# A change to a kernel

A Trainium2 kernel in raw Bass. Each change is traced through the code before it is run; then its result is given, and at the end why.

## The inputs

From the reference program:

~~~python
D_MODEL = 1024
BATCH = 1
SEQ = 256
DEPTH = 2
N_MIXERS = 3
D_FF = 2816
N_SUB = 3
EPS = 1e-6
A_HEADS = 8
A_DK = D_MODEL // A_HEADS
A_DV = D_MODEL // A_HEADS
A_CHUNK = 64
B_HEADS = 8
B_DH = D_MODEL // (2 * B_HEADS)
B_ROT = B_DH // 4
ROPE_THETA = 500000.0
Q_BLOCK = 128
C_WIDTH = 3
N_A = (DEPTH + 2) // N_MIXERS
N_B = (DEPTH + 1) // N_MIXERS
N_C = DEPTH // N_MIXERS
HEAD_DIM = 64
NSA_HEADS = 8
NSA_KV_GROUPS = 2
NSA_HPG = NSA_HEADS // NSA_KV_GROUPS
NSA_WIDTH = NSA_HEADS * HEAD_DIM
KV_WIDTH = NSA_KV_GROUPS * HEAD_DIM
CMP_BLOCK = 32
CMP_STRIDE = 16
CMP_HIDDEN = 128
SEL_BLOCK = 64
SEL_TOPK = 16
WINDOW = 512
GM_GROUPS = 8
GM_CHUNK = 128
GM_WIDTH = GM_GROUPS * HEAD_DIM
N_BRANCH = 2
ROPE_THETA_2 = 10000.0
NEG = -1e30
FORCE = 1e4
IN_SIZES = [NSA_WIDTH, 6 * KV_WIDTH, 3 * NSA_HEADS, 2 * GM_WIDTH, D_MODEL, D_MODEL]
IN_WIDTH = sum(IN_SIZES)
IN_SPLITS = np.cumsum(IN_SIZES)[:-1].tolist()
_drawn_inputs = setup_inputs
def setup_inputs(seed=0):
    out = dict(first_inputs(seed))
    for name, value in second_inputs(seed + 1).items():
        if name != "x":
            out[name + "_2"] = value
    return out
def setup_inputs(seed=0):
    import zlib
    import numpy as np
    out = dict(_drawn_inputs(seed))
    spreads = {}
    factors = {'a_onorm': 4.339,
     'b_qk_g': 5.111,
     'b_subln': 54.256,
     'cmp_pe_2': 52.242,
     'gm_ln_g_2': 61.268,
     'gm_ln_b_2': 69.567,
     'gm_bs_2': 46.308,
     'cmp_w1_2': 3.975,
     'cmp_w2_2': 3.597,
     'ffn_w_in_2': 3.253,
     'ffn_w_out_2': 3.278}
    for name, (base, spread) in spreads.items():
        noise = np.random.default_rng([zlib.crc32(name.encode()), seed]).standard_normal(out[name].shape)
        drawn = base * np.exp(spread * noise) if base else spread * noise
        out[name] = __import__('jax').numpy.asarray(drawn.astype(out[name].dtype))
    for name, factor in factors.items():
        out[name] = (out[name] * factor).astype(out[name].dtype)
    return out
~~~

## The kernel

This version passes the check below. Parts that the changes do not touch are left out, as marked.

~~~python
import math
from contextlib import ExitStack
import concourse.bass as bass
from concourse import mybir
F32 = mybir.dt.float32
F32R = mybir.dt.float32r
I32 = mybir.dt.int32
ACT = mybir.ActivationFunctionType
ALU = mybir.AluOpType
AX = mybir.AxisListType.X
P = 128
S = 256
NT = S // P
D = 1024
ND = D // P
# ... lines 16 to 19 left out
RING = 3
ADA_RING = 2
START_RING = 5
ARENA = 13312
MODS = 9 * ND
EPS = 1e-6
NEG = -1e30
NCMP = (S - 32) // 16 + 1
LAMBDA_INIT = 0.8 - 0.6 * math.exp(-0.3)
TWO_PI = 2.0 * math.pi
PI_A = 6.28125
PI_B = math.floor((TWO_PI - PI_A) * 2 ** 19) / 2 ** 19
PI_C = TWO_PI - PI_A - PI_B
C_ID = 0
# ... lines 34 to 42 stand in the diff
C_SIN = C_COS + NT * 32
C_CCOS = C_SIN + NT * 32
C_CSIN = C_CCOS + 32
C_FREQ = C_CSIN + 32
C_END = C_FREQ + 16
N_CONST = 2
# ... lines 49 to 55 stand in the diff
PIECES_C = (whole((512, 0)) + whole((1024,), 280) + whole((1816, 1304, 2328, 2840, 3352, 3864))
            + [(k0, C_IN + h * 512, 512) for h in range(2) for k0 in (0, 4)]
            + [(k0, C_OUT + h * 512, 512) for k0 in (0, 4) for h in range(2)])
class Tally:
    def __init__(self, **credits):
        self.n, self.i, self.per = dict(credits), None, {}
    def next(self, sem, by=1):
        name = label(sem)
        self.n[name] = self.n.get(name, 0) + by
        per = self.per.get(name, 0) if self.i is not None else 0
        return self.i * per + self.n[name] if per else self.n[name]
    def enter(self, i, per):
        self.i, self.per, self.before = i, {label(s): k for s, k in per}, dict(self.n)
# ... lines 69 to 76 left out
def bc(ap, shape):
    return ap.broadcast_to(shape)
def build(nc, T, out, upto=99):
    with ExitStack() as ctx:
        def sb(name, shape, dt=F32):
            return ctx.enter_context(nc.sbuf_tensor(name, shape, dt))
        def sem(name):
            return ctx.enter_context(nc.semaphore(name))
        PY = ctx.enter_context(nc.psum_tensor("PY", [P, 4, 512], F32))
        GU = ctx.enter_context(nc.psum_tensor("GU", [P, 2, 512], F32))
        TM = ctx.enter_context(nc.psum_tensor("TM", [P, 2, 512], F32))
# ... lines 88 to 94 left out
        xH = sb("xH", [P, ND, S], F32R)
        xL = sb("xL", [P, ND, S], F32R)
# ... lines 97 to 102 left out
        cst = sb("cst", [P, C_END])
        M = sb("M", [P, ARENA])
# ... lines 105 to 110 left out
        vb = sb("vb", [P, P])
# ... lines 112 to 128 left out
        modf = M[:, 0:2 * D].rearrange("p (t d s) -> p t d s", t=NT, d=ND)
        diag = M[:, 2 * D:2 * D + NT * P].rearrange("p (t s) -> p t s", t=NT)
        start_ = [M[:, ARENA - (n + 1) * PIECE:ARENA - n * PIECE] for n in range(START_RING)]
        PT = PY[:, :, :].rearrange("p (t b) (d s) -> p t (b d) s", t=NT, s=P)
        xH2 = xH[:, :, :].rearrange("p (b d) s -> p b (d s)", d=2)
# ... lines 134 to 145 stand in the diff
        vB = M[:, 6 * D:8 * D].rearrange("p (t n) -> p t n", t=NT)
        p_ = [M[:, n * D:(n + 1) * D].rearrange("p (m s) -> p m s", s=S) for n in (8, 9)]
        a_ = [M[:, (20 + n) * 512:(21 + n) * 512].rearrange("p (h s) -> p h s", s=S) for n in range(2)]
        aT = [M[:, (22 + n) * 512:(23 + n) * 512] for n in range(2)]
        rot = M[:, 24 * 512:25 * 512].rearrange("p (n t g d) -> p n t g d", n=4, t=NT, g=8)
        on_ = [M[:, n * D:(n + 1) * D] for n in range(NT)]
# ... lines 152 to 187 left out
        st8 = sb("st8", [P, 4, 32])
        GUf = GU[:, :, :].rearrange("p b n -> p (b n)")
        PAf = PY[:, 0:2, :].rearrange("p b n -> p (b n)")
        PBf = PY[:, 2:4, :].rearrange("p b n -> p (b n)")
        TMf = TM[:, :, :].rearrange("p b n -> p (b n)")
# ... lines 193 to 196 left out
        s_raw = [sem(f"s_raw{i}") for i in range(RING)]
        s_high = sem("s_high")
        s_split = sem("s_split")
        s_eaten = sem("s_eaten")
# ... lines 201 to 220 left out
        s_xh = sem("s_xh")
        s_xl = sem("s_xl")
# ... lines 223 to 230 left out
        s_ht = sem("s_ht")
        s_hh = sem("s_hh")
        s_hl = sem("s_hl")
        s_out = sem("s_out")
        s_readA = sem("s_readA")
# ... lines 236 to 244 stand in the diff
        s_o = sem("s_o")
        s_sq = sem("s_sq")
        s_hvar = sem("s_hvar")
        s_hsd = sem("s_hsd")
# ... lines 249 to 273 left out
        s_on = sem("s_on")
        s_ot = sem("s_ot")
        ADA_FIRST = 4
        MIXER_CHUNKS = (14, 15)
# ... lines 278 to 287 left out
        def _(sp):
            t = Tally()
            def load(src, words=PIECE):
                slot = t.next("piece") % RING
                sp.wait_ge(s_split, t.next(s_split))
                for g in range(2):
                    half = slice(g * words // 2, (g + 1) * words // 2)
                    sp.dma_start(raw[:, slot, half], src[:, half]).then_inc(s_raw[slot], 16)
# ... lines 296 to 315 left out
            def load_spatial(i):
                sp.dma_start(ws_, T["gm_ws"][i].rearrange("t (g s) -> t g s", s=P)).then_inc(s_gm, 16)
                for k, name in enumerate(("gm_ln_g_2", "gm_ln_b_2")):
                    sp.dma_start(ln_[:, k, :], T[name][i].unsqueeze(0).broadcast_to([P, 512])).then_inc(s_gm, 16)
# ... lines 320 to 328 stand in the diff
                        load_compression(l - 2)
                    if l > 1 and n == 7:
# ... lines 331 to 339 stand in the diff
                if n > START_RING:
                    sp.wait_ge(s_startfree, n - START_RING)
                sp.dma_start(start_[slot], T["ada_t"][2 * c + q]).then_inc(s_start[slot], 16)
            def load_cond(k):
                sp.dma_start(cond[:, :], T["cond"][k:k + 1, :].broadcast_to([P, D])).then_inc(s_cond, 16)
            def load_ada(c, q):
                v = T["ada_t"].rearrange("(c q) p n -> q p c n", q=2)
                slot = t.next("ada") % ADA_RING
                sp.wait_ge(s_adafree, t.next(s_adafree))
                sp.dma_start(ada[:, slot, :], v[q, :, bass.ds(c, 1), :].rearrange("p c n -> p (c n)")
                             ).then_inc(s_ada[slot], 16)
            def late_constants():
                sp.dma_start(cst[:, P:C_END], T["table"][:, P:C_END]).then_inc(s_late, 16)
# ... lines 353 to 393 left out
            sp.dma_start(ident, T["table"][:, C_ID:C_ID + P]).then_inc(s_const, 16)
# ... lines 395 to 418 left out
        def _(act):
            t = Tally(done=RING)
            def cut(words=PIECE, early=0):
                slot, to = t.next("piece") % RING, t.next("weights") % RING
                act.wait_ge(s_raw[slot], t.next(s_raw[slot], 32))
                act.wait_ge(s_eaten, t.next(s_eaten) - early)
                act.activation(wH[:, to, 0:words], raw[:, slot, 0:words], ACT.Copy).then_inc(s_high, 1)
# ... lines 426 to 430 left out
            def root_table():
                act.activation(st[:, 7:8], ones[:, :], ACT.Sqrt)
# ... lines 433 to 446 left out
            def norm(l, j, before):
# ... lines 448 to 451 left out
                for i in range(NT):
# ... lines 453 to 461 left out
                    def modulate(b):
                        for d in (2 * b, 2 * b + 1):
                            ins = act.activation(modf[:, i, d, :], PT[:, i, d, :], ACT.Identity,
                                                 bias=mod[:, m + d:m + d + 1], scale=scl[:, d:d + 1])
# ... lines 466 to 484 left out
            def hidden_high():
                act.wait_ge(s_ht, t.next(s_ht))
                act.activation(hH[:, :, :].rearrange("p f s -> p (f s)"), TM[:, 0, :], ACT.Copy).then_inc(s_hh, 1)
            def silu_tile(i):
                if i == 0:
                    act.wait_ge(s_up, t.next(s_up))
                else:
                    act.wait_ge(s_eaten, t.next("done", 2))
                act.activation(sh[:, 0, i, :], GU[:, i, 0:CF], ACT.Silu).then_inc(s_silu, 1)
            def high_tile(i):
                act.wait_ge(s_ht, t.next(s_ht))
                toks = slice(i * P, (i + 1) * P)
                act.activation(hHt[:, :, :] if i else hH[:, :, toks],
                               TM[:, 0, :].rearrange("p (f s) -> p f s", f=2)[:, :, toks], ACT.Copy).then_inc(s_hh, 1)
            def ffn(l, j, before):
# ... lines 500 to 520 left out
                act.activation(gT[0:rows, :], TM[0:rows, 1, 0:P], ACT.Copy).then_inc(s_grow, 1)
# ... lines 522 to 537 left out
            def head_norm(src, dst):
                act.wait_ge(s_o, t.next(s_o))
                act.activation(dst, src, ACT.Square).then_inc(s_sq, 1)
            def head_root(n):
                act.wait_ge(s_hvar, t.next(s_hvar))
                act.activation(st8[:, 1, 0:n], st8[:, 0, 0:n], ACT.Sqrt).then_inc(s_hsd, 1)
            def evacuate(dst, src, func=ACT.Copy):
                act.wait_ge(s_eaten, t.next("done", 2))
                act.activation(dst, src, func).then_inc(s_readA, 1)
            def chained(instruction):
                instruction.then_inc(s_act, 1)
                act.wait_ge(s_act, t.next(s_act))
# ... lines 550 to 595 stand in the diff
                act.activation(xH2[:, b, :], PY[:, b, :], ACT.Copy).then_inc(s_xh, 1)
            def exponentials(u, width):
                act.wait_ge(s_max, t.next(s_max))
                for m in range(4):
                    ins = act.activation(p_[u % 2][:, m, 0:width], p_[u % 2][:, m, 0:width], ACT.Exp,
                                         bias=stu[:, u % 2, m:m + 1], accum_out=stu[:, u % 2, 4 + m:5 + m])
                ins.then_inc(s_exp, 1)
            def weights_out(u, width):
                act.wait_ge(s_at, t.next(s_at))
                act.activation(aT[u % 2][:, 0:width], TM[:, u % 2, 0:width], ACT.Copy).then_inc(s_aT, 1)
            def diff():
# ... lines 607 to 612 left out
                for c in range(4):
                    banks = GUf if c % 2 == 0 else PAf
                    act.wait_ge(s_eaten, t.next("done", 2))
                    act.activation(sq_, banks, ACT.Square).then_inc(s_sq, 1)
# ... lines 617 to 619 left out
                    act.wait_ge(s_ot, t.next(s_ot))
                    dst = (qT if c < 2 else kT)[:, 4 * (c % 2):4 * (c % 2) + 4, :].rearrange("p h s -> p (h s)")
                    act.activation(dst, TMf, ACT.Copy).then_inc(s_aT, 1)
# ... lines 623 to 641 left out
            def turned(dst, src):
                act.wait_ge(s_ot, t.next(s_ot))
                act.activation(dst, src, ACT.Copy).then_inc(s_aT, 1)
            def nsa(l):
# ... lines 646 to 649 left out
                act.wait_ge(s_ot, t.next(s_ot))
                src = TMf.rearrange("p (j g q n two) -> p j two n g q", j=2, g=2, q=16, two=2)
# ... lines 652 to 744 left out
        def _(dve):
            t = Tally(done=RING)
            def chained(instruction):
                instruction.then_inc(s_dve, 1)
                dve.wait_ge(s_dve, t.next(s_dve))
            def cut(words=PIECE):
                slot, to = t.next("piece") % RING, t.next("weights") % RING
                dve.wait_ge(s_high, t.next(s_high))
                dve.tensor_tensor(wL[:, to, 0:words], raw[:, slot, 0:words], wH[:, to, 0:words],
                                  ALU.subtract).then_inc(s_split, 1)
# ... lines 755 to 772 left out
            def ada_store(c, free, count):
                dve.wait_ge(free, count)
                at = 4 * c
# ... lines 776 to 798 left out
            def chunk(c):
                ada_products(0)
                ada_products(1)
                ada_store(c, s_adafree, t.next(s_adafree, 2))
# ... lines 803 to 855 left out
            def hidden_low():
                dve.wait_ge(s_hh, t.next(s_hh))
                dve.tensor_tensor(hL[:, :, :].rearrange("p f s -> p (f s)"), TM[:, 0, :],
                                  hH[:, :, :].rearrange("p f s -> p (f s)"), ALU.subtract).then_inc(s_hl, 1)
            def hidden_tile(i):
                dve.wait_ge(s_silu, t.next(s_silu))
                dve.tensor_tensor(sh[:, 1, i, :], sh[:, 0, i, :], GU[:, i, CF:2 * CF], ALU.mult).then_inc(s_h, 1)
            def low_tile(i):
                dve.wait_ge(s_hh, t.next(s_hh))
                toks = slice(i * P, (i + 1) * P)
                dve.tensor_tensor(hLt[:, :, :] if i else hL[:, :, toks],
                                  TM[:, 0, :].rearrange("p (f s) -> p f s", f=2)[:, :, toks],
                                  hHt[:, :, :] if i else hH[:, :, toks], ALU.subtract).then_inc(s_hl, 1)
# ... lines 869 to 911 left out
            def head_norm(src, groups, width, spread, sq):
                dve.wait_ge(s_sq, t.next(s_sq))
                chained(dve.tensor_reduce(st8[:, 2, 0:groups], sq, AX, ALU.add))
                dve.tensor_scalar(st8[:, 0, 0:groups], st8[:, 2, 0:groups], 1.0 / width, EPS,
                                  ALU.mult, ALU.add).then_inc(s_hvar, 1)
                dve.wait_ge(s_hsd, t.next(s_hsd))
                chained(dve.reciprocal(st8[:, 3, 0:groups], st8[:, 1, 0:groups]))
                chained(dve.tensor_tensor(spread, src, bc(st8[:, 3, 0:groups].unsqueeze(2), [P, groups, width]),
                                          ALU.mult))
# ... lines 921 to 954 stand in the diff
                    mask = cst[:, C_LEVEL + (n - 1) * P:C_LEVEL + n * P].bitcast(I32)
                    ins = dve.copy_predicated(att, bc(mask.unsqueeze(1), [P, 8, P]), src)
                else:
# ... lines 958 to 1014 stand in the diff
            def lambda_and_angles():
                prod = wrap[:, :, :, :].rearrange("p a t n -> p (a t n)")
                for n in range(2):
                    at = 2 * P + n * P
                    chained(dve.tensor_tensor(vb2[:, at:at + 64], vb2[:, at:at + 64], vb2[:, at + 64:at + P], ALU.mult))
                    chained(dve.tensor_reduce(lam[:, n:n + 1], vb2[:, at:at + 64], AX, ALU.add))
# ... lines 1021 to 1039 left out
            def mask_and_max(u, tile, banks):
                dve.wait_ge(s_score, t.next(s_score))
                src, dst, width = banks.rearrange("p (m s) -> p m s", s=S), p_[u % 2], P * (tile + 1)
# ... lines 1043 to 1072 left out
            def diff():
# ... lines 1074 to 1076 left out
                q4 = qk_.rearrange("p (t g n) -> p t g n", t=NT, n=64)
                shape = [P, NT, 8, 8]
                for c in range(4):
                    banks = GUf if c % 2 == 0 else PAf
# ... lines 1081 to 1114 left out
            def keys_rotated(src, branch):
                x4 = src.rearrange("p t (g n) -> p t g n", g=2)
                shape, d = [P, NT, 2, 32], kd_[:, branch]
# ... lines 1118 to 1135 left out
            def nsa(l):
# ... lines 1137 to 1174 left out
                shape = [NCMP, 2, 32]
# ... lines 1176 to 1205 left out
                at = 2 * ND + 12 * ND + (l - 2) * 8
# ... lines 1207 to 1266 left out
            def out_norm(tile):
                by_head = lambda a: a.rearrange("p (g n) -> p g n", n=P)
# ... lines 1269 to 1314 left out
        def _(pe):
# ... lines 1316 to 1372 left out
            def down_last(i):
                a = slice(i * P, (i + 1) * P)
                for h in range(2):
# ... lines 1376 to 1380 left out
                    ins.then_inc(s_eaten if i and h else s_y, 1)
# ... lines 1382 to 1385 left out
            def ffn(l, j):
# ... lines 1387 to 1397 left out
                pe.wait_ge(s_split, t.next(s_split))
# ... lines 1399 to 1401 left out
                token_tile(GU[:, 1, :], 0, slot, 1).then_inc(s_eaten, 1)
# ... lines 1403 to 1411 left out
                pe.transpose(TM[0:rows, 1, 0:P], gcol[:, 0:rows], ident).then_inc(s_gt, 1)
# ... lines 1413 to 1418 left out
                pe.wait_ge(s_split, t.next(s_split))
                token_tile(GU[:, 0, :], 1, ups, 0).then_inc(s_up, 1)
                pe.wait_ge(s_split, t.next(s_split))
# ... lines 1422 to 1425 left out
                token_tile(GU[:, 1, :], 1, ups, 1).then_inc(s_eaten, 1)
                pe.wait_ge(s_split, t.next(s_split))
# ... lines 1428 to 1431 left out
                down_tile(1, downs, False).then_inc(s_eaten, 1)
                pe.wait_ge(s_hl, t.next(s_hl))
                down_last(1)
            def token_tile(bank, q, slot, i, width=512, tiles=(0, ND - 1)):
                for k in range(4):
                    d = 4 * q + k
                    a, b = slice(i * P, (i + 1) * P), slice(k * width, (k + 1) * width)
                    ins = times_three([bank], xH[:, d, a], xL[:, d, a], [wH[:, slot, b]], [wL[:, slot, b]],
                                      d == tiles[0], d == tiles[1])
                return ins
            def by_token(banks, q, width=512, tiles=(0, ND - 1)):
                slot = t.next("piece") % RING
# ... lines 1444 to 1453 stand in the diff
                        o = banks[:, n * S:(n + 1) * S]
                        pe.matmul(o, wH[:, slot, w], xH[:, d, :], start=(d == 0 and n % 2 == 0), stop=False,
                                  skip_group_check=True)
# ... lines 1457 to 1463 stand in the diff
                slots = [t.next("piece") % RING for _ in range(2)]
                for i in range(NT):
                    for h in range(2):
                        if i == 0:
# ... lines 1468 to 1533 stand in the diff
                banks = (PAf if double and u % 2 else PBf).rearrange("p (m s) -> p m s", s=S)
                if u > double:
                    pe.wait_ge(s_scored, t.next(s_scored))
                for n, h in enumerate(heads):
                    for c in range(2):
                        r = slice(c * 64, (c + 1) * 64)
# ... lines 1540 to 1549 left out
            def diff():
                norm_and_first()
                A, B = [GU[:, i, :] for i in range(NT)], [PY[:, i, :] for i in range(NT)]
                keys = lambda h: kT[:, h, :]
                heads = lambda u: (2 * (u % 4), 2 * (u % 4) + 1)
                for c in range(1, 6):
                    if c > 1:
                        pe.wait_ge(s_readD, t.next(s_readD))
# ... lines 1558 to 1563 left out
                pe.wait_ge(s_readA, t.next(s_readA, 2))
                scores(1, 0, keys, heads(1))
                for u in range(8):
# ... lines 1567 to 1570 left out
                    if u == 4:
                        pe.wait_ge(s_readD, t.next(s_readD))
# ... lines 1573 to 1578 left out
                    if u % 4 == 3:
                        ins.then_inc(s_o, 1)
                t.next(s_scored, 2)
                pe.wait_ge(s_readD, t.next(s_readD))
                pe.wait_ge(s_on, t.next(s_on, 2))
                for d in range(ND):
                    for i in range(NT):
                        ins = pe.transpose(PYt[:, d, i * P:(i + 1) * P], on_[i][:, d * P:(d + 1) * P], ident)
                    if d % 2:
                        ins.then_inc(s_ot, 1)
                pe.wait_ge(s_xl, t.next(s_xl, 4))
# ... lines 1590 to 1608 left out
            def nsa(l):
                norm_and_first()
                A, B = [GU[:, i, :] for i in range(NT)], [PY[:, i, :] for i in range(NT)]
                def chunk(banks, width=512):
                    for q in range(2):
                        by_token([b[:, 0:width] for b in banks], q, width)
# ... lines 1615 to 1665 left out
                for i in range(NT):
                    for h in range(4):
                        for c in range(2):
                            r = slice(c * 64, (c + 1) * 64)
                            at = 64 * i + 16 * h
# ... lines 1671 to 1691 left out
                for u in range(8):
# ... lines 1693 to 1696 left out
                    for m in range(4):
                        for k in range(tile + 1):
                            dst = TMf[:, (2 * m + k) * P:(2 * m + k + 1) * P] if tile else \
# ... lines 1700 to 1702 left out
                    if 1 <= u <= 6:
                        if u % 2:
                            pe.wait_ge(s_readA, t.next(s_readA))
# ... lines 1706 to 1714 left out
                    if u % 4 == 3:
                        ins.then_inc(s_o, 1)
                pe.wait_ge(s_scored, t.next(s_scored))
                pe.wait_ge(s_readA, t.next(s_readA, 3))
                turn_tiles(PBf, lambda i, d: yo_[:, i, d * P:(d + 1) * P])
                pe.wait_ge(s_xl, t.next(s_xl, 2))
# ... lines 1721 to 1727 left out
                pe.wait_ge(s_xl, t.next(s_xl))
# ... lines 1729 to 1732 left out
                pe.wait_ge(s_xl, t.next(s_xl))
                project_last(1)
            pe.sem_inc(s_eaten, RING)
# ... lines 1736 to 1745 left out
def table():
    import numpy as np
    a = np.zeros((P, C_END), np.float32)
    p = np.arange(P)
# ... lines 1750 to 1756 stand in the diff
                                                       & (p[:, None] // m % 2 == 0) & (p[None, :] // m % 2 == 1))
    ends = np.arange(NCMP) * 16 + 31
    token = np.arange(S)
    seen = (ends[None, :] <= token[:, None]).reshape(NT, P, NCMP).transpose(1, 0, 2).reshape(P, -1)
    a[:, C_CMPM:C_CMPM + NT * NCMP] = seen
    a[:, C_CMPN:C_CMPN + NT * NCMP] = np.where(seen, 0.0, NEG)
    inv = np.float32(1.0) / (10000.0 ** (np.arange(0, 64, 2) / 64)).astype(np.float32)
    for at, f in ((C_COS, np.cos), (C_SIN, np.sin)):
        v = f((token.astype(np.float32)[:, None] * inv[None, :]).astype(np.float64))
        a[:, at:at + NT * 32] = v.reshape(NT, P, 32).transpose(1, 0, 2).reshape(P, -1)
    for at, f in ((C_CCOS, np.cos), (C_CSIN, np.sin)):
# ... lines 1768 to 1813 left out
~~~

## The check

Each version is built for the chip and then run in the instruction-level simulator with its race detector on. The run must end, and the outputs must be finite and agree with the reference within bounds. A version can fail by a data race, a semaphore race, a deadlock, NaN or inf, wrong values, a read of memory that it has not written, or a refusal by the build. The simulator fills memory that was never written with NaN and refuses most reads of bytes that still belong to an earlier tile. The race detector takes semaphore waits and drains, with what follows from them, as order. Queue order serves between TensorE's matmuls and transposes, except in the row-tile case below; on another engine it does not order a compute instruction's write after an earlier compute instruction's read, whatever the distance. It also counts as data races, when nothing orders them, two engines on one PSUM bank and 32-partition quadrant, reads included; two matmuls from different row tiles of one tiling mode into one bank and quadrant; and two Pool instructions in which different Q7 cores both read or both write the same 16 partitions, the cores being counted from each operand's start partition. A wait on an engine's compute instruction covers its earlier compute instructions. Most reads of SBUF or PSUM bytes last written under another tensor's name are refused, padding included.

## Change 1, to the kernel above

~~~diff
--- before.py
+++ after.py
@@ -34,9 +34,8 @@
 C_ZERO = C_ID + P
 C_CAUSAL = C_ZERO + P
 C_TRIL = C_CAUSAL + P
-C_SCAN = C_TRIL + P
 NLEVEL = 7
-C_LEVEL = C_SCAN + 4 * S
+C_LEVEL = C_TRIL + P
 C_CMPM = C_LEVEL + NLEVEL * P
 C_CMPN = C_CMPM + NT * NCMP
 C_COS = C_CMPN + NT * NCMP
@@ -49,7 +48,7 @@
 N_LATE = 6
 def whole(order, width=512):
     return [(k0, lo, width) for lo in order for k0 in (0, 4)]
-PIECES_A = whole((2 * D, D, 0, 2 * D + 512, 3 * D, 3 * D + 512, D + 512, 512)) + [
+PIECES_A = whole((2 * D, D, 0, D + 512, 512, 3 * D, 2 * D + 512, 3 * D + 512)) + [
     (k0, 4 * D + lo, 512) for k0 in (0, 4) for lo in (0, 512)]
 PIECES_B = whole([h * 512 for h in range(6)]) + whole([3 * D + h * 512 for h in range(2)])
 C_IN, C_OUT = 4376, 4376 + D
@@ -134,12 +133,15 @@
         xL2 = xL[:, :, :].rearrange("p (b d) s -> p b (d s)", d=2)
         ident = cst[:, C_ID:C_ID + P]
         shf = sh[:, :, :, :].rearrange("p a t f -> p (a t f)")
-        k_, q_, b_ = (M[:, n * D:(n + 1) * D] for n in range(3))
-        E = [M[:, n * D:(n + 1) * D] for n in (3, 4, 5)]
-        att = M[:, 6 * D:7 * D].rearrange("p (h s) -> p h s", s=P)
-        attX = M[:, 7 * D:7 * D + 512].rearrange("p (h s) -> p h s", s=P)
-        v_ = M[:, 7 * D + 512:9 * D + 512].rearrange("p (t n) -> p t n", t=NT)
-        g_ = M[:, 9 * D + 512:11 * D + 512].rearrange("p (t n) -> p t n", t=NT)
+        keys_ = [M[:, n * D:(n + 1) * D] for n in (0, 3)]
+        query_ = [M[:, n * D:(n + 1) * D] for n in (1, 4)]
+        total_ = query_
+        swept_ = [M[:, n * D:(n + 1) * D] for n in (2, 5)]
+        keep_ = M[:, 6 * D:7 * D]
+        att = M[:, 7 * D:8 * D].rearrange("p (h s) -> p h s", s=P)
+        attX = M[:, 8 * D:8 * D + 512].rearrange("p (h s) -> p h s", s=P)
+        v_ = M[:, 8 * D + 512:10 * D + 512].rearrange("p (t n) -> p t n", t=NT)
+        g_ = M[:, 10 * D + 512:12 * D + 512].rearrange("p (t n) -> p t n", t=NT)
         qk_, sq_ = M[:, 0:D], M[:, D:2 * D]
         qT = M[:, 2 * D:4 * D].rearrange("p (h s) -> p h s", s=S)
         kT = M[:, 4 * D:6 * D].rearrange("p (h s) -> p h s", s=S)
@@ -236,9 +238,7 @@
         s_readD = sem("s_readD")
         s_key = sem("s_key")
         s_sigq = sem("s_sigq")
-        s_ln = sem("s_ln")
-        s_expo = sem("s_expo")
-        s_decay = sem("s_decay")
+        s_first = sem("s_first")
         s_z = sem("s_z")
         s_gram = sem("s_gram")
         s_sel = sem("s_sel")
@@ -320,9 +320,9 @@
             def load_mixer(w, pieces, l):
                 at = 0
                 for n, (k0, lo, width) in enumerate(pieces):
-                    if l == 0 and n == 16:
-                        load_ada(MIXER_CHUNKS[0], 0)
-                        load_ada(MIXER_CHUNKS[0], 1)
+                    if l == 0 and n in (3, 6):
+                        load_ada(MIXER_CHUNKS[n // 6], 0)
+                        load_ada(MIXER_CHUNKS[n // 6], 1)
                     if n == 10:
                         gate_in(l, 1)
                     if l > 1 and n == 4:
@@ -331,9 +331,6 @@
                         load_spatial(l - 2)
                     load(w[:, at:at + 4 * width], 4 * width)
                     at += 4 * width
-                if l == 0:
-                    load_ada(MIXER_CHUNKS[1], 0)
-                    load_ada(MIXER_CHUNKS[1], 1)
             def load_start(c, q):
                 n = t.next("start")
                 slot = n % START_RING
@@ -550,46 +547,49 @@
             def high_out(dst, src):
                 act.wait_ge(s_ot, t.next(s_ot))
                 act.activation(dst, src, ACT.Copy).then_inc(s_xh, 1)
+            def key(grp):
+                act.wait_ge(s_eaten, t.next("done", 2))
+                if grp:
+                    act.wait_ge(s_z, 1)
+                act.activation(keys_[grp], PAf, ACT.Sigmoid, scale=-1.0)
+                act.activation(keep_, PAf, ACT.Sigmoid).then_inc(s_key, 1)
+            def query(grp):
+                act.wait_ge(s_eaten, t.next("done", 2))
+                act.activation(query_[grp], GUf, ACT.Silu).then_inc(s_sigq, 1)
             def hgrn():
                 norm(0, 1, "ffn")
                 cut()
                 evacuate(v_[:, :, 0:512], GU[:, :, :])
                 cut()
                 cut()
-                for grp in range(2):
-                    forget, query = (GUf, PAf) if grp else (PAf, GUf)
-                    act.wait_ge(s_eaten, t.next("done", 2))
-                    act.activation(k_, forget, ACT.Sigmoid, scale=-1.0)
-                    act.activation(E[0], forget, ACT.Abs).then_inc(s_key, 1)
-                    if grp == 0:
-                        cut()
-                    act.wait_ge(s_eaten, t.next("done", 2))
-                    act.activation(E[1], query, ACT.Sigmoid).then_inc(s_sigq, 1)
-                    if grp == 0:
-                        cut()
-                    act.wait_ge(s_key, t.next(s_key))
-                    chained(act.activation(E[0], E[0], ACT.Exp, scale=-1.0))
-                    act.activation(E[0], E[0], ACT.Ln, bias=1.0).then_inc(s_ln, 1)
-                    if grp == 0:
-                        cut()
-                        cut()
-                        evacuate(v_[:, :, 512:D], PY[:, 0:2, :])
-                    for n in range(9):
-                        if n < 8:
-                            act.wait_ge(s_expo, t.next(s_expo))
-                            e = E[(n + 1) % 3]
-                            act.activation(e, e, ACT.Exp).then_inc(s_decay, 1)
-                        if grp == 0 and n < 6 or grp == 1 and n in (6, 8):
-                            cut()
-                        if grp == 0 and n == 3:
-                            evacuate(g_[:, :, 0:512], GU[:, :, :], ACT.Silu)
-                        if grp == 0 and n == 5:
-                            evacuate(g_[:, :, 512:D], PY[:, 0:2, :], ACT.Silu)
-                    head_norm(TMf, E[0])
-                    head_root(8)
-                    high_out(xH[:, 4 * grp:4 * grp + 4, :].rearrange("p d s -> p (d s)"), GUf if grp else PBf)
-                cut()
-                cut()
+                key(0)
+                cut()
+                cut()
+                query(0)
+                cut()
+                cut()
+                key(1)
+                cut()
+                cut()
+                query(1)
+                cut()
+                cut()
+                head_norm(GUf, keys_[0])
+                evacuate(g_[:, :, 0:512], PY[:, 0:2, :], ACT.Silu)
+                cut()
+                head_root(8)
+                cut()
+                evacuate(v_[:, :, 512:D], PY[:, 0:2, :])
+                cut()
+                cut()
+                high_out(xH[:, 0:4, :].rearrange("p d s -> p (d s)"), GUf)
+                evacuate(g_[:, :, 512:D], PY[:, 0:2, :], ACT.Silu)
+                cut()
+                root_table()
+                head_norm(GUf, keys_[1])
+                head_root(8)
+                cut()
+                high_out(xH[:, 4:8, :].rearrange("p d s -> p (d s)"), TMf)
                 t.next("done", 4)
             def high_bank(b):
                 act.wait_ge(s_ot, t.next(s_ot))
@@ -921,34 +921,26 @@
             def low_out(dst, src, high):
                 dve.wait_ge(s_xh, t.next(s_xh))
                 dve.tensor_tensor(dst, src, high, ALU.subtract).then_inc(s_xl, 1)
-            def exponents(n, e):
-                if n < 8:
-                    m = 1 << (n - 1)
-                    b4, e4 = (a.rearrange("p (g two m) -> p g two m", two=2, m=m) for a in (b_, e))
-                    shape = [P, 4 * S // (2 * m), m]
-                    ref = bc(b4[:, :, 0, m - 1:m], shape)
-                    if m < 64:
-                        dve.tensor_tensor(e4[:, :, 1, :], b4[:, :, 1, :], ref, ALU.subtract)
-                    else:
-                        dve.tensor_copy(e4[:, :, 1, :], b4[:, :, 1, :])
-                    dve.tensor_tensor(e4[:, :, 0, :], ref, b4[:, :, 0, :], ALU.subtract).then_inc(s_expo, 1)
-                    return
-                b4, e4 = (a.rearrange("p (h c m) -> p h c m", h=4, c=4) for a in (b_, e))
-                chained(dve.tensor_tensor(e4[:, :, 0:2, :], bc(b4[:, :, 0:2, 63:64], [P, 4, 2, 64]), b4[:, :, 0:2, :],
-                                          ALU.subtract))
-                chained(dve.tensor_copy(e4[:, :, 2:4, :], b4[:, :, 2:4, :]))
-                dve.tensor_tensor(e4[:, :, 0, :], e4[:, :, 0, :], bc(b4[:, :, 1, 63:64], [P, 4, 64]), ALU.add)
-                dve.tensor_tensor(e4[:, :, 3, :], e4[:, :, 3, :], bc(b4[:, :, 2, 63:64], [P, 4, 64]),
-                                  ALU.add).then_inc(s_expo, 1)
-            def decayed(n, e):
+            def blocks(a, m):
+                return a.rearrange("p (g two m) -> p g two m", two=2, m=m)
+            def total(grp, n):
+                return keep_ if n == 0 else total_[grp][:, D - (D >> (n - 1)):D - (D >> n)]
+            def double(grp, n):
+                f = total(grp, n - 1).rearrange("p (g two) -> p g two", two=2)
+                chained(dve.tensor_tensor(total(grp, n), f[:, :, 0], f[:, :, 1], ALU.mult))
+            def sweep(grp, n):
                 m = 1 << (n - 1)
-                dve.wait_ge(s_decay, t.next(s_decay))
-                e4, q4, k4 = (a.rearrange("p (g two m) -> p g two m", two=2, m=m) for a in (e, q_, k_))
-                dve.tensor_tensor(e4[:, :, 1, :], e4[:, :, 1, :], q4[:, :, 1, :], ALU.mult)
-                dve.tensor_tensor(e4[:, :, 0, :], e4[:, :, 0, :], k4[:, :, 0, :], ALU.mult).then_inc(s_z, 1)
-            def select(n):
-                dve.wait_ge(s_gram, t.next(s_gram))
-                src = (PBf if n % 2 == 0 else TMf).rearrange("p (h s) -> p h s", s=P)
+                f = total(grp, n - 1).rearrange("p (g two) -> p g two", two=2)
+                q4, k4 = blocks(swept_[grp], m), blocks(keys_[grp], m)
+                shape = [P, 4 * S // (2 * m), m]
+                dve.tensor_tensor(q4[:, :, 1, :], q4[:, :, 1, :], bc(f[:, :, 0:1], shape), ALU.mult)
+                dve.tensor_tensor(k4[:, :, 0, :], k4[:, :, 0, :], bc(f[:, :, 1:2], shape), ALU.mult).then_inc(s_z, 1)
+            def first_sweep(grp):
+                dve.wait_ge(s_key, t.next(s_key))
+                dve.wait_ge(s_sigq, t.next(s_sigq))
+                dve.tensor_tensor(swept_[grp], query_[grp], keep_, ALU.mult).then_inc(s_first, 1)
+            def select(grp, n):
+                src = (TMf if (9 * grp + n) % 2 else PBf).rearrange("p (h s) -> p h s", s=P)
                 if n == 0:
                     ins = dve.tensor_tensor(att, src, bc(ident.unsqueeze(1), [P, 8, P]), ALU.mult)
                 elif n < 8:
@@ -958,57 +950,85 @@
                     ins = dve.tensor_copy(attX, src[:, 0:4, :])
                 ins.then_inc(s_sel, 1)
                 dve.wait_ge(s_sel, t.next(s_sel))
+            def level(grp, n):
+                dve.wait_ge(s_gram, t.next(s_gram))
+                if n == 1:
+                    double(grp, 1)
+                if 1 <= n < 8:
+                    sweep(grp, n)
+                if 2 <= n < 7:
+                    double(grp, n)
+                select(grp, n)
+            def by_head(a):
+                return a.rearrange("p (g n) -> p g n", n=P)
+            def square_sums(grp):
+                dve.wait_ge(s_sq, t.next(s_sq))
+                chained(dve.tensor_reduce(st8[:, 2, 0:8], by_head(keys_[grp]), AX, ALU.add))
+                dve.tensor_scalar(st8[:, 0, 0:8], st8[:, 2, 0:8], 1.0 / P, EPS, ALU.mult, ALU.add).then_inc(s_hvar, 1)
+            def normed(grp):
+                dve.wait_ge(s_hsd, t.next(s_hsd))
+                chained(dve.reciprocal(st8[:, 3, 0:8], st8[:, 1, 0:8]))
+                chained(dve.tensor_tensor(by_head(swept_[grp]), by_head(GUf), bc(st8[:, 3, 0:8].unsqueeze(2), [P, 8, P]),
+                                          ALU.mult))
+            def weighed(grp):
+                o = by_head(swept_[grp])
+                chained(dve.tensor_tensor(o, o, bc(vb[:, 0:P].unsqueeze(1), [P, 8, P]), ALU.mult))
+                o = swept_[grp].rearrange("p (t n) -> p t n", t=NT)
+                dve.tensor_tensor(o, o, g_[:, :, grp * 512:(grp + 1) * 512], ALU.mult).then_inc(s_on, 1)
             def hgrn():
                 dve.wait_ge(s_late, N_LATE * 16)
                 cut()
-                cut()
-                cut()
-                for grp in range(2):
-                    forget, query = (GUf, PAf) if grp else (PAf, GUf)
-                    dve.wait_ge(s_key, t.next(s_key))
-                    dve.tensor_scalar(b_, forget, 0.0, None, ALU.min).then_inc(s_readD, 1)
-                    if grp == 0:
-                        cut()
-                    dve.wait_ge(s_sigq, t.next(s_sigq))
-                    dve.tensor_tensor(q_, E[1], query, ALU.mult).then_inc(s_readD, 1)
-                    dve.wait_ge(s_readD, t.next(s_readD, 2))
-                    if grp == 0:
-                        cut()
-                    dve.wait_ge(s_ln, t.next(s_ln))
-                    chained(dve.tensor_tensor(E[1], b_, E[0], ALU.subtract))
-                    chained(dve.tensor_tensor_scan(b_, cst[:, C_SCAN:C_SCAN + 4 * S], E[1], 0.0, ALU.mult, ALU.add))
-                    if grp == 0:
-                        cut()
-                        cut()
-                    for n in range(9):
-                        if n < 8:
-                            exponents(n + 1, E[(n + 1) % 3])
-                        if n:
-                            decayed(n, E[n % 3])
-                            select(n - 1)
-                        if grp == 0 and n < 6 or grp == 1 and n == 7:
-                            cut()
-                    select(8)
-                    if grp == 1:
-                        cut()
-                    by_head = lambda a: a.rearrange("p (g n) -> p g n", n=P)
-                    head_norm(by_head(TMf), 8, P, by_head(q_), by_head(E[0]))
-                    chained(dve.tensor_tensor(by_head(q_), by_head(q_), bc(vb[:, 0:P].unsqueeze(1), [P, 8, P]),
-                                              ALU.mult))
-                    by_tile = q_.rearrange("p (t n) -> p t n", t=NT)
-                    dve.tensor_tensor(by_tile, by_tile, g_[:, :, grp * 512:(grp + 1) * 512], ALU.mult
-                                      ).then_inc(s_on, 1)
-                    if grp == 1:
-                        chunk(MIXER_CHUNKS[0])
-                    d = slice(4 * grp, 4 * grp + 4)
-                    low_out(xL[:, d, :].rearrange("p d s -> p (d s)"), GUf if grp else PBf,
-                            xH[:, d, :].rearrange("p d s -> p (d s)"))
+                chunk(MIXER_CHUNKS[0])
+                cut()
+                cut()
+                chunk(MIXER_CHUNKS[1])
+                cut()
+                cut()
+                first_sweep(0)
+                cut()
+                level(0, 0)
+                cut()
+                level(0, 1)
+                cut()
+                level(0, 2)
+                level(0, 3)
+                cut()
+                level(0, 4)
+                level(0, 5)
+                cut()
+                level(0, 6)
+                first_sweep(1)
+                level(0, 7)
+                cut()
+                level(0, 8)
+                dve.wait_ge(s_o, t.next(s_o))
+                level(1, 0)
+                square_sums(0)
+                level(1, 1)
+                normed(0)
+                cut()
+                level(1, 2)
+                weighed(0)
+                level(1, 3)
+                cut()
+                level(1, 4)
+                level(1, 5)
+                level(1, 6)
+                cut()
+                level(1, 7)
+                cut()
+                low_out(xL[:, 0:4, :].rearrange("p d s -> p (d s)"), GUf, xH[:, 0:4, :].rearrange("p d s -> p (d s)"))
+                level(1, 8)
+                cut()
+                square_sums(1)
+                normed(1)
+                weighed(1)
+                cut()
+                low_out(xL[:, 4:8, :].rearrange("p d s -> p (d s)"), TMf, xH[:, 4:8, :].rearrange("p d s -> p (d s)"))
+                t.next(s_o)
                 t.next(s_ot, 2)
                 t.next(s_on, 2)
                 t.next(s_readA, 4)
-                cut()
-                cut()
-                chunk(MIXER_CHUNKS[1])
             def low_bank(b):
                 dve.wait_ge(s_xh, t.next(s_xh))
                 dve.tensor_tensor(xL2[:, b, :], PY[:, b, :], xH2[:, b, :], ALU.subtract).then_inc(s_xl, 1)
@@ -1444,10 +1464,8 @@
                 pe.wait_ge(s_split, t.next(s_split))
                 token_tile(banks[0], q, slot, 0, width, tiles)
                 token_tile(banks[1], q, slot, 1, width, tiles).then_inc(s_eaten, 1)
-            def by_channel(banks, q):
-                slot = t.next("piece") % RING
-                pe.wait_ge(s_split, t.next(s_split))
-                for k in range(4):
+            def channel_part(banks, q, slot, ks):
+                for k in ks:
                     d = 4 * q + k
                     for n in range(4):
                         w = slice(k * 512 + n * P, k * 512 + (n + 1) * P)
@@ -1457,7 +1475,11 @@
                         pe.matmul(o, wH[:, slot, w], xL[:, d, :], start=False, stop=False, skip_group_check=True)
                         ins = pe.matmul(o, wL[:, slot, w], xH[:, d, :], start=False, stop=(d == ND - 1),
                                         skip_group_check=True)
-                ins.then_inc(s_eaten, 1)
+                return ins
+            def by_channel(banks, q):
+                slot = t.next("piece") % RING
+                pe.wait_ge(s_split, t.next(s_split))
+                channel_part(banks, q, slot, range(4)).then_inc(s_eaten, 1)
             def project(q, h):
                 by_token([PY[:, 2 * i + h, :] for i in range(NT)], q)
             def project_last(q):
@@ -1468,66 +1490,109 @@
                             pe.wait_ge(s_split, t.next(s_split))
                         token_tile(PY[:, 2 * i + 1, :] if q is None else PY[:, 2 * i + h, :], h if q is None else q,
                                    slots[h], i).then_inc(s_eaten if i else s_y, 1)
+            def gram(grp, n):
+                if n == 0:
+                    pe.wait_ge(s_first, t.next(s_first))
+                if n > 1:
+                    pe.wait_ge(s_z, t.next(s_z))
+                at = 9 * grp + n
+                if at > 1:
+                    pe.wait_ge(s_sel, at - 1)
+                dst, kk, qq = (a.rearrange("p (h s) -> p h s", s=P) for a in (
+                    TMf if (9 * grp + n) % 2 else PBf, keys_[grp], swept_[grp] if n else query_[grp]))
+                for h in range(8 if n < 8 else 4):
+                    if n < 8:
+                        ins = pe.matmul(dst[:, h, :], kk[:, h, :], qq[:, h, :], start=True, stop=True)
+                    else:
+                        ins = pe.matmul(dst[:, h, :], kk[:, 2 * h, :], qq[:, 2 * h + 1, :], start=True, stop=True)
+                ins.then_inc(s_gram, 1)
+            def attend(grp):
+                pe.wait_ge(s_sel, 9 * (grp + 1))
+                for h in range(4):
+                    c = slice((4 * grp + h) * P, (4 * grp + h + 1) * P)
+                    pe.matmul(GU[:, 0, h * P:(h + 1) * P], att[:, 2 * h, :], v_[:, 0, c], start=True, stop=True)
+                    pe.matmul(GU[:, 1, h * P:(h + 1) * P], att[:, 2 * h + 1, :], v_[:, 1, c], start=True, stop=False)
+                    ins = pe.matmul(GU[:, 1, h * P:(h + 1) * P], attX[:, h, :], v_[:, 0, c], start=False, stop=True)
+                ins.then_inc(s_o, 1)
+            def turn_heads(grp, dst):
+                pe.wait_ge(s_on, t.next(s_on))
+                for h in range(4):
+                    for i in range(NT):
+                        ins = pe.transpose(dst[:, h * S + i * P:h * S + (i + 1) * P],
+                                           swept_[grp][:, i * 512 + h * P:i * 512 + (h + 1) * P], ident)
+                ins.then_inc(s_ot, 1)
             def hgrn():
                 norm_and_first()
-                A, B = [GU[:, i, :] for i in range(NT)], [PY[:, i, :] for i in range(NT)]
+                B = [PY[:, i, :] for i in range(NT)]
+                def open_piece():
+                    slot = t.next("piece") % RING
+                    pe.wait_ge(s_split, t.next(s_split))
+                    return slot
                 by_channel(PAf, 0)
                 by_channel(PAf, 1)
                 pe.wait_ge(s_readA, t.next(s_readA))
                 by_channel(GUf, 0)
                 by_channel(GUf, 1)
-                pe.wait_ge(s_readD, t.next(s_readD))
-                by_token(B, 0)
-                by_token(B, 1)
-                for grp in range(2):
-                    if grp == 1:
-                        pe.wait_ge(s_readD, t.next(s_readD, 2))
-                    for n in range(9):
-                        if n:
-                            pe.wait_ge(s_z, t.next(s_z))
-                        if n > 1:
-                            pe.wait_ge(s_sel, t.next(s_sel))
-                        dst = (PBf if n % 2 == 0 else TMf).rearrange("p (h s) -> p h s", s=P)
-                        e = E[n % 3].rearrange("p (h s) -> p h s", s=P)
-                        kk, qq = (k_.rearrange("p (h s) -> p h s", s=P), q_.rearrange("p (h s) -> p h s", s=P)
-                                  ) if n == 0 else (e, e)
-                        for h in range(8 if n < 8 else 4):
-                            if n < 8:
-                                ins = pe.matmul(dst[:, h, :], kk[:, h, :], qq[:, h, :], start=True, stop=True)
-                            else:
-                                ins = pe.matmul(dst[:, h, :], kk[:, 2 * h, :], qq[:, 2 * h + 1, :],
-                                                start=True, stop=True)
-                        ins.then_inc(s_gram, 1)
-                        if grp == 0 and n < 8:
-                            if n == 0:
-                                pe.wait_ge(s_readD, t.next(s_readD))
-                            if n == 2:
-                                pe.wait_ge(s_readA, t.next(s_readA))
-                            if n == 4 or n == 6:
-                                pe.wait_ge(s_readA, t.next(s_readA))
-                            if n < 4:
-                                by_token(A if n < 2 else B, n % 2)
-                            else:
-                                by_channel(GUf if n < 6 else PAf, n % 2)
-                    pe.wait_ge(s_sel, t.next(s_sel, 2))
-                    for h in range(4):
-                        c = slice((4 * grp + h) * P, (4 * grp + h + 1) * P)
-                        pe.matmul(TM[:, 0, h * P:(h + 1) * P], att[:, 2 * h, :], v_[:, 0, c], start=True, stop=True)
-                        pe.matmul(TM[:, 1, h * P:(h + 1) * P], att[:, 2 * h + 1, :], v_[:, 1, c],
-                                  start=True, stop=False)
-                        ins = pe.matmul(TM[:, 1, h * P:(h + 1) * P], attX[:, h, :], v_[:, 0, c],
-                                        start=False, stop=True)
-                    ins.then_inc(s_o, 1)
-                    if grp == 1:
-                        pe.wait_ge(s_xl, t.next(s_xl))
-                        project(0, 0)
-                        project(0, 1)
-                    pe.wait_ge(s_on, t.next(s_on))
-                    for h in range(4):
-                        for i in range(NT):
-                            ins = pe.transpose((GUf if grp else PBf)[:, h * S + i * P:h * S + (i + 1) * P],
-                                               q_[:, i * 512 + h * P:i * 512 + (h + 1) * P], ident)
-                    ins.then_inc(s_ot, 1)
+                pe.wait_ge(s_key, t.next(s_key))
+                by_channel(PAf, 0)
+                gram(0, 0)
+                slot = open_piece()
+                channel_part(PAf, 1, slot, (0, 1))
+                gram(0, 1)
+                channel_part(PAf, 1, slot, (2, 3)).then_inc(s_eaten, 1)
+                gram(0, 2)
+                pe.wait_ge(s_sigq, t.next(s_sigq))
+                slot = open_piece()
+                channel_part(GUf, 0, slot, (0, 1))
+                gram(0, 3)
+                channel_part(GUf, 0, slot, (2, 3)).then_inc(s_eaten, 1)
+                gram(0, 4)
+                slot = open_piece()
+                channel_part(GUf, 1, slot, (0, 1))
+                gram(0, 5)
+                channel_part(GUf, 1, slot, (2, 3)).then_inc(s_eaten, 1)
+                gram(0, 6)
+                pe.wait_ge(s_key, t.next(s_key))
+                slot = open_piece()
+                token_tile(B[0], 0, slot, 0)
+                gram(0, 7)
+                token_tile(B[1], 0, slot, 1).then_inc(s_eaten, 1)
+                gram(0, 8)
+                slot = open_piece()
+                token_tile(B[0], 1, slot, 0)
+                gram(1, 0)
+                pe.wait_ge(s_sigq, t.next(s_sigq))
+                attend(0)
+                token_tile(B[1], 1, slot, 1).then_inc(s_eaten, 1)
+                gram(1, 1)
+                pe.wait_ge(s_readA, t.next(s_readA))
+                slot = open_piece()
+                token_tile(B[0], 0, slot, 0)
+                gram(1, 2)
+                token_tile(B[1], 0, slot, 1).then_inc(s_eaten, 1)
+                gram(1, 3)
+                slot = open_piece()
+                token_tile(B[0], 1, slot, 0)
+                gram(1, 4)
+                token_tile(B[1], 1, slot, 1).then_inc(s_eaten, 1)
+                gram(1, 5)
+                pe.wait_ge(s_readA, t.next(s_readA))
+                slot = open_piece()
+                token_tile(B[0], 0, slot, 0)
+                gram(1, 6)
+                token_tile(B[1], 0, slot, 1).then_inc(s_eaten, 1)
+                gram(1, 7)
+                turn_heads(0, GUf)
+                slot = open_piece()
+                token_tile(B[0], 1, slot, 0)
+                gram(1, 8)
+                token_tile(B[1], 1, slot, 1).then_inc(s_eaten, 1)
+                pe.wait_ge(s_xl, t.next(s_xl))
+                attend(1)
+                pe.wait_ge(s_readA, t.next(s_readA))
+                project(0, 0)
+                project(0, 1)
+                turn_heads(1, TMf)
                 pe.wait_ge(s_xl, t.next(s_xl))
                 project_last(1)
             def scores(u, tile, keys, heads, queries=qT, double=True):
@@ -1750,7 +1815,6 @@
     a[:, C_ID:C_ID + P] = np.eye(P)
     a[:, C_CAUSAL:C_CAUSAL + P] = np.where(p[None, :] <= p[:, None], 0.0, NEG)
     a[:, C_TRIL:C_TRIL + P] = p[None, :] <= p[:, None]
-    a[:, C_SCAN:C_SCAN + 4 * S] = np.arange(4 * S) % 64 != 0
     for n in range(NLEVEL):
         m = 1 << n
         a[:, C_LEVEL + n * P:C_LEVEL + (n + 1) * P] = ((p[:, None] // (2 * m) == p[None, :] // (2 * m))
~~~

### Trace

1. Hunks in order.
 - Constants: `C_SCAN` goes and `C_LEVEL` moves to `C_TRIL + P`; `PIECES_A` is reordered to v0, f0, q0, f1, q1, g0, v1, g1, out.
 - Arena views: `keys_`, `query_`/`total_`, `swept_`, `keep_`, `att`, `attX`, `v_`, `g_` in `M`.
 - Semaphores: `s_ln`, `s_expo`, `s_decay` become `s_first`.
 - SP: the two ada chunks load before pieces 3 and 6.
 - ACT, DVE, PE: `hgrn` rewritten; decays become products, and attention output moves from TM to GU.
 - `table()`: the scan row goes.

2. Constants and space. The table writer and users of `C_LEVEL` use the same names; the scan row's writer and printed reader both go. The last view is `g_ = M[:, 10 * D + 512:12 * D + 512]`, ending at 12800, below 13312. `M` itself does not grow. `keep_` 6D-7D, `att` 7D-8D, `attX` to 8D+512 and `v_` to 10D+512 are disjoint.

3. Do the decay products have right shapes? `total(grp, n)` gives n=1: 0:512, n=2: 512:768, n=6: 992:1008, 16 values. `sweep` n=1, m=1: 512 blocks, f is `keep_` as 512 pairs. n=4, m=8: 64 blocks, total(3) has 128 values. n=7, m=64: 8 blocks, total(6) gives 8 pairs. A head is 256 columns, so no pair crosses heads. Gram n follows sweep n-1, so its blocks have length 2^(n-1), which is the mask's m; gram 8 joins two 128-blocks. Values match the former log-space form, and sigmoid factors lie in 0 to 1, so nothing overflows.

4. Do piece counts agree? PE: two in `norm_and_first`, then 2, 2, 2 (f1), 2 (q1), 6 token pieces, 4 projections: 20. The old ACT body cuts 3+4+6+2+2=17; the new one 1+2+2+2+2+2+1+1+2+1+1=17. DVE old 3+4+6+1+1+2=17; new 5+3+3+6=17. So their first cut is piece 3. ACT's `done` claims are 2+8+6 both times. Columns match: `key(0)` sees f0 in PAf, `query(0)` q0 in GUf, and the PY evacuations are g0, v1, g1.

5. Is the level chain ordered? `gram` waits `s_sel >= at-1`; at=2 reuses PBf once select 0 has read it, at=9 uses TM after select 7, at=17 TM after select 15. `level` waits `s_gram` before `sweep` changes `keys_` and `swept_`. Gram n>1 waits the next `s_z`; 7 sweeps meet 7 waits per group. DVE's own read of an earlier sweep is ordered through that gram's semaphore: sweep n-1, `s_z`, gram n, `s_gram`, sweep n. `double` is chained. `total_` overwrites `query_` at level 1, after gram 0 and, through `s_first`, after `first_sweep`. Closed.

6. Can `key(1)` overwrite `keep_` too soon? It has `act.wait_ge(s_z, 1)`; that increment is on sweep(0,1)'s second product, after the chained `double(0,1)`. Later sweeps of group 0 use `total_`. Group 1's `first_sweep` waits `s_key` 2.

7. Does the ring stall? ACT cut k needs piece k-3 eaten. DVE stands at cut 10 before level(0,2): ACT needs `key(1)`, so pieces 6, 7 eaten and `s_z` 1. PE eats 7 after gram(0,1), needing only `s_first`; level(0,1) precedes cut 10. Cut 12 needs 9 eaten, after gram(0,5), whose level(0,4) precedes it. Cut 13 needs 10, after gram(0,7); level(0,7) needs its `s_key` 2 and sweep 6, both earlier.
 DVE then waits `s_o`: PE needs split 11, gram(1,0) with `first_sweep(1)`, and select 8; all are earlier on DVE. ACT's `head_root` follows cut 14 (piece 11 eaten after `attend(0)`), and `normed(0)` precedes DVE's cut 14, which ACT has made by then. Cut 17 needs 14 eaten after gram(1,6), already met. The last cut 19 needs 16, whose `project(0, 0)` needs `s_xl` 1 and `s_readA` 4, both before it. No cycle.

8. Does SP stall? Chunk 14 is loaded before piece 3, chunk 15 before piece 6. DVE cuts 3, runs the first chunk, cuts 4 and 5, runs the second, then needs piece 6. The order agrees.

9. Bank clashes? `by_channel(PAf, 0)` for f1 waits `s_key`; q1 into GU waits `s_sigq`; token pieces into PY 0-1 wait `s_key` 2, then `s_readA` 2 and 3; projection waits 4. Grams hold PY 2-3 and TM, apart from ACT's PY 0-1. `attend(0)` waits `s_sigq` 2 before writing GU, and DVE waits `s_o` before level(1,0) rewrites `att`. ACT's Square on GU precedes `normed` through `s_sq`, `s_hvar`, `s_hsd`. `turn_heads(0, GUf)` waits `s_on`, and `attend(1)` waits `s_xl`, behind both GU readers. Matmuls onto one accumulating bank are only split in time by grams in other banks, so no `has_written` bits are cleared between their halves; the Trainium skill's PSUM page scopes that clearing to one bank and quadrant.

10. Does `high_out` overwrite `xH[:, 0:4]` while PE still needs it? Piece 14 uses d 0-3 and precedes `turn_heads(0)`, whose `s_ot` releases ACT; piece 15 uses d 4-7. Projection q=0 reads d 0-3 after `s_xl` 1. `xH[:, 4:8]` is replaced only after `turn_heads(1)`, behind piece 15. Tensor engine matmuls complete in program order by the Trainium skill's TensorE page.

11. Are the norm scratches safe? `keys_[0]` takes squares after `s_o`, behind all group-0 grams. `swept_` is rewritten after gram 8's `s_gram`. `g_` halves are written by ACT before the root that DVE awaits. Second use of `st8` rows follows the `s_hvar`/`s_hsd` exchange. `root_table` is an existing helper; its destination's other users are left out.

12. Are later tallies kept? `s_readD` loses its four increments and four PE waits together. `s_readA` 4, `s_on` 2, `s_ot` 2, `s_o` 2 and `s_xl` 2 match their increments. `gram`'s absolute `s_sel` values fit a single pass at layer 0.

13. The scratch that `chunk` uses is in lines left out; its earlier position on DVE, beside ACT's evacuation of v0 and `key(0)`, cannot be checked. Its `s_adafree` count keeps its order.

14. Forecast: no printed line yields a fault. The riskiest new access is ACT's write of `xH[:, 0:4]` inside the last token pieces; it is closed by `ins.then_inc(s_ot, 1)` after piece 14 and by piece 15 using q=1. What remains is the unseen chunk scratch. The version should pass.

Verdict before the run: it passes the check (chance of passing: 80 in 100).

### Result

The version passed the check. It also gave the right result on a Trainium2 chip.

## Why change 1 passed

A near version failed with a data race:

~~~text
RaceCondition: Single-core race (core 0)
WRITE(xH) without proper synchronization with prior op READ(xH) which is PE instruction #1535, but this WRITE is only synchronized with PE instructions through #1533.
Prior Instruction I-7037 :  PE Matmult out=[dt.float32@PY_set:[[2048, 128], [1, 512]]] in=[dt.float32r@wL_set+4096:[[6144, 128], [1, 512]], dt.float32r@xH_set:[[2048, 128], [1, 128]]] start_tensor_calc=False stop_tensor_calc=False tile_size=(128, 128) tile_position=(0, 0) 
[cut]
~~~

From that version to this one:

~~~diff
--- before.py
+++ after.py
@@ -582,6 +582,6 @@
                 evacuate(v_[:, :, 512:D], PY[:, 0:2, :])
                 cut()
+                cut()
                 high_out(xH[:, 0:4, :].rearrange("p d s -> p (d s)"), GUf)
-                cut()
                 evacuate(g_[:, :, 512:D], PY[:, 0:2, :], ACT.Silu)
                 cut()
@@ -1016,7 +1016,7 @@
                 level(1, 6)
                 cut()
+                level(1, 7)
+                cut()
                 low_out(xL[:, 0:4, :].rearrange("p d s -> p (d s)"), GUf, xH[:, 0:4, :].rearrange("p d s -> p (d s)"))
-                level(1, 7)
-                cut()
                 level(1, 8)
                 cut()
@@ -1577,5 +1577,4 @@
                 token_tile(B[1], 1, slot, 1).then_inc(s_eaten, 1)
                 gram(1, 5)
-                turn_heads(0, GUf)
                 pe.wait_ge(s_readA, t.next(s_readA))
                 slot = open_piece()
@@ -1584,4 +1583,5 @@
                 token_tile(B[1], 0, slot, 1).then_inc(s_eaten, 1)
                 gram(1, 7)
+                turn_heads(0, GUf)
                 slot = open_piece()
                 token_tile(B[0], 1, slot, 0)
~~~

The most breakable place is ACT's `high_out(xH[:, 0:4, :]...)`, which overwrites the normed input with attention output while gate pieces still read it. Its own wait is only on `s_ot`, raised by `turn_heads(0, GUf)`. In the near version that call stood after `gram(1, 5)`, ahead of the q=0 piece whose `token_tile` calls read `xH[:, d, a]` for d 0 to 3.

The message fits. Its matmul reads `xH_set` with no offset and `wL_set+4096`, which is slot 2, k=0, since the row is 6144 = 3 × 2048; piece 14 has slot 14 % 3 = 2. It writes bank 0 of `PY_set`. This is likely `token_tile(B[0], 0, slot, 0)`.

Here `turn_heads(0, GUf)` follows `gram(1, 7)`, behind both tiles of piece 14, and piece 15 uses q=1, d 4 to 7. The `cut()` moved from after `high_out` to before it also appears to wait until piece 14 is eaten; no run with either move alone is shown. `low_out` on `xL[:, 0:4, :]` follows through `s_xh`.

The deciding rule, that another engine's write needs a wait covering the earlier read, comes from the check and the message. That matmuls complete in program order, so `s_ot` covers piece 14, is from the Trainium skill's TensorE page.

The trace in hindsight. Step 10 decided it, naming the access that raced in the near version and the `s_ot` order that closes it; it omitted the second `cut()` ahead of `high_out`.

Step 9 is false in "only split in time by grams in other banks": between the two halves of B[1]'s sum for g0 also come `token_tile(B[0], 1, slot, 0)` and `attend(0)`, and for g1 `turn_heads(0, GUf)`. All use other banks, so the conclusion stands.

Step 12 is false in "four PE waits": PE lost three waits on `s_readD`, taking 1 + 1 + 2 = 4 counts; DVE lost its own two as well.

Steps 11 and 13 rested on left-out lines for the other users of `root_table`'s destination and for `chunk`'s scratch; the simulator pass settles both for the check.

To carry over. When a buffer is reused in place for a later result, check that the semaphore releasing the overwrite is raised after the last matmul that reads those slices, particularly when the raising call is moved among interleaved weight pieces.
